# A change to a kernel

A Trainium2 kernel in raw Bass. Each change is traced through the code before it is run; then its result is given, and at the end why.

## The inputs

From the reference program:

~~~python
D_MODEL = 1024
BATCH = 1
SEQ = 1024
DEPTH = 2
DEC_BATCH = 8
DEC_SEQ = 4
PAST_LEN = 256
PAGE_SIZE = 128
N_MIXERS = 2
N_CONV_LAYERS = (DEPTH + 1) // 2
N_ATTN_LAYERS = DEPTH // 2
N_HEADS = 16
HEAD_DIM = D_MODEL // N_HEADS
CONV_WIDTH = 3
D_FF = 2816
Q_BLOCK = 128
NORM_EPS = 1e-6
SB_BIAS_MEAN = -6.0
kernel_name = "hybrid_shortconv_stickbreaking_convffn_step"
_drawn_inputs = setup_inputs
def setup_inputs(seed: int = 0) -> dict:
    key = jax.random.key(seed)
    ks = jax.random.split(key, 24)
    n_pages = PAST_LEN // PAGE_SIZE
    n_used = DEC_BATCH * n_pages
    n_pool = (5 * n_used + 3) // 4
    nrm = jax.random.normal
    f32 = jnp.float32
    d, w = D_MODEL, CONV_WIDTH
    perm = jax.random.permutation(ks[0], n_pool)[:n_used]
    page_table = perm.reshape(DEC_BATCH, n_pages).astype(jnp.int32)
    return {
        "x_prompt": nrm(ks[1], (BATCH, SEQ, d), f32),
        "x_sample": nrm(ks[2], (DEC_BATCH, DEC_SEQ, d), f32),
        "cache_k": nrm(ks[3], (N_ATTN_LAYERS, n_pool, PAGE_SIZE, N_HEADS, HEAD_DIM), f32),
        "cache_v": nrm(ks[4], (N_ATTN_LAYERS, n_pool, PAGE_SIZE, N_HEADS, HEAD_DIM), f32),
        "state_conv": nrm(ks[5], (N_CONV_LAYERS, DEC_BATCH, w - 1, d), f32),
        "state_ffn": nrm(ks[6], (DEPTH, DEC_BATCH, w - 1, D_FF), f32),
        "page_table": page_table,
        "norm_mix": 1.0 + 0.02 * nrm(ks[7], (DEPTH, d), f32),
        "norm_ffn": 1.0 + 0.02 * nrm(ks[8], (DEPTH, d), f32),
        "norm_final": 1.0 + 0.02 * nrm(ks[9], (d,), f32),
        "w_sc_in": nrm(ks[10], (N_CONV_LAYERS, d, 3 * d), f32) * d ** -0.5,
        "w_sc_dw": nrm(ks[11], (N_CONV_LAYERS, w, d), f32) * w ** -0.5,
        "w_sc_out": nrm(ks[12], (N_CONV_LAYERS, d, d), f32) * d ** -0.5,
        "w_qkv": nrm(ks[13], (N_ATTN_LAYERS, d, 3 * d), f32) * d ** -0.5,
        "w_o": nrm(ks[14], (N_ATTN_LAYERS, d, d), f32) * d ** -0.5,
        "sb_bias": SB_BIAS_MEAN + 0.5 * nrm(ks[19], (N_ATTN_LAYERS, N_HEADS), f32),
        "w_ffn_up": nrm(ks[15], (DEPTH, d, 2 * D_FF), f32) * d ** -0.5,
        "w_ffn_dw": nrm(ks[16], (DEPTH, w, D_FF), f32) * w ** -0.5,
        "b_ffn_dw": 0.01 * nrm(ks[17], (DEPTH, D_FF), f32),
        "w_ffn_down": nrm(ks[18], (DEPTH, D_FF, d), f32) * D_FF ** -0.5,
    }
def setup_inputs(seed=0):
    import zlib
    import numpy as np
    out = dict(_drawn_inputs(seed))
    spreads = {}
    factors = {'norm_final': 8.123,
     'sb_bias': 29.728,
     'b_ffn_dw': 8.0,
     'cache_k': 8.0,
     'cache_v': 8.0,
     'w_o': 8.0}
    for name, (base, spread) in spreads.items():
        noise = np.random.default_rng([zlib.crc32(name.encode()), seed]).standard_normal(out[name].shape)
        drawn = base * np.exp(spread * noise) if base else spread * noise
        out[name] = __import__('jax').numpy.asarray(drawn.astype(out[name].dtype))
    for name, factor in factors.items():
        out[name] = (out[name] * factor).astype(out[name].dtype)
    return out
~~~

## The kernel

This version passes the check below. Parts that the changes do not touch are left out, as marked.

~~~python
import concourse.bass as bass
from concourse import mybir
from contextlib import ExitStack
P = 128
D = 1024
KC = D // P
SEQ = 1024
NB, NT = 8, 4
NS = NB * NT
T = SEQ + NS
TJ = 3
TW = T // TJ
# ... lines 13 to 15 left out
H, DH = 16, 64
PAGES, PG = 2, 128
PAST = PAGES * PG
# ... lines 19 to 28 left out
RAW, SPLIT = 2, 3
# ... lines 30 to 63 left out
RING, QUAD_BANK, MEAN_BANK = 6, 6, 7
FIRST_BANK = [0, 1, 2, 3, 4, 5, 0, 1, 2]
# ... lines 66 to 70 left out
QT = SEQ // P
STEPS = QT
TILE = [QT - 1 - s for s in range(STEPS)]
WIDTH = [P * (i + 1) for i in TILE]
WIDE = [i >= 4 for i in TILE]
N_WIDE = sum(WIDE)
CHUNKS = 3 * TJ
PER_HEAD = 2 * STEPS
PER_TURN = 2 * (STEPS + N_WIDE)
PER_SECOND = 2 * N_WIDE
PER_VALUES = STEPS + N_WIDE
TURN_0, VALUES_0, FIRST_0, OUT_0 = 4, 5, 1, 1
# ... lines 83 to 94 left out
def pair_count(pair, more=None):
    if more is None:
        return lambda per, n: pair * per + n
    return lambda per, n: pair * (2 * per) + (more * per + n)
Y_BY_DVE = (0, 4, 8)
Y_BY_POOL = [KC - n for n in Y_BY_DVE]
def build(nc, x_in, weights, taps_sc, taps_ffn, state_sc, state_ffn, gains, bias_heads, bias_rows,
# ... lines 102 to 105 left out
    ds = bass.ds
    ctx = ExitStack()
    with ctx:
# ... lines 109 to 112 left out
        top = [base]
        def at(offset, name, shape, dt):
            return nc.alloc_sbuf_tensor_at(name, shape, dt, offset=offset)
        def size(shape, dt):
            n = 1
            for d in shape[1:]:
                n *= d
            return -(-n * (2 if dt == bf16 else 4) // 32) * 32
        def sb(name, shape, dt=f32):
            t = at(top[0], name, shape, dt)
            top[0] += size(shape, dt)
            assert top[0] <= base + arena, name
            return t
        x = sb("x", [P, KC, T])
        h_at = top[0]
        h_hi = sb("h_hi", [P, KC, T], f32r)
        h_lo = sb("h_lo", [P, KC, T], f32r)
        h_end = top[0]
# ... lines 131 to 134 left out
        ident = sb("ident", [P, P])
        ident_b = sb("ident_b", [P, P], bf16)
        diag_b = sb("diag_b", [P, P], bf16)
        new_b = sb("new_b", [P, NB // 2, NS], bf16)
# ... lines 139 to 145 left out
        bias_r = sb("bias_r", [P, 2])
# ... lines 147 to 150 left out
        page_row = sb("page_row", [1, NB * PAGES], i32)
        rstd = sb("rstd", [P, T])
        overlay = top[0]
        mixed = sb("mixed", [P, KC, T])
        after_mixed = top[0]
        ext = [sb(f"ext{n}", [P, T + CW - 1]) for n in range(2)]
        smp = [sb(f"smp{n}", [P, NB, CW - 1 + NT]) for n in range(2)]
        y = [sb(f"y{n}", [P, T]) for n in range(2)]
        square = [sb(f"square{n}", [P, T]) for n in range(2)]
        total = sb("total", [P, T])
        c_gate = [sb(f"c_gate{n}", [P, T]) for n in range(2)]
        new_ffn = sb("new_ffn", [P, FC, (1 + NB) * (CW - 1)])
        rstd2 = total
        quad = sb("quad", [P, TW])
        top[0] = overlay
        a_hi = sb("a_hi", [P, 2, 2, T], f32r)
        a_lo = sb("a_lo", [P, 2, 2, T], f32r)
        assert top[0] == after_mixed
        q_s = sb("q_s", [P, KC, NS])
# ... lines 170 to 179 stand in the diff
        w_second = [sb(f"w_second{h}", [P, 4, P]) for h in range(2)]
        top[0] = base
        beta = [[sb(f"beta{n}{h}", [P, SEQ]) for h in range(2)] for n in range(2)]
        keep = [sb(f"keep{h}", [P, SEQ]) for h in range(2)]
# ... lines 184 to 199 stand in the diff
        x_spill = nc.dram_tensor("x_spill", (KC, P, T), f32, kind="Internal").ap()
        bank = [ctx.enter_context(nc.psum_tensor(f"bank{n}", [P, 3 if n < 2 else 2, 512], f32)) for n in range(3)]
        out = [bank[0], bank[1]]
        spare = bank[2]
        def result(s):
            return out[s][:, :, 0:TW]
        score = [out[1][:, 0:2, :].rearrange("p a b -> p (a b)"), spare[:, :, :].rearrange("p a b -> p (a b)")]
        def prompt_block(n):
            return slice(n % TJ * TW, min((n % TJ + 1) * TW, SEQ))
        def wide(t):
            return t.rearrange("p (a b) -> p a b", a=TJ)
        def projected(n):
            return bank[n // 3][:, n % 3, 0:TW]
        def tokens(j):
# ... lines 214 to 221 stand in the diff
        def sem(name):
            return ctx.enter_context(nc.semaphore(name))
        raw_loaded = [sem(f"raw_loaded{n}") for n in range(RAW)]
        w_high = sem("w_high")
        w_split = sem("w_split")
# ... lines 227 to 235 left out
        s_o_rows = sem("s_o_rows")
        s_o_turned = sem("s_o_turned")
# ... lines 238 to 249 left out
        made = sem("made")
        x_spilled = sem("x_spilled")
        x_back = sem("x_back")
        lin_full = sem("lin_full")
        lin_taken = sem("lin_taken")
        q_copied = sem("q_copied")
        k_copied = sem("k_copied")
        qk_high = sem("qk_high")
        qk_ready = sem("qk_ready")
        v_copied = sem("v_copied")
        k_stored = sem("k_stored")
        v_stored = sem("v_stored")
        att_out = sem("att_out")
# ... lines 263 to 281 left out
        keep_done = sem("keep_done")
# ... lines 283 to 287 left out
        pv_done = sem("pv_done")
        page_k_in = [sem(f"page_k_in{n}") for n in range(4)]
        page_v_in = [sem(f"page_v_in{n}") for n in range(4)]
        page_ids = sem("page_ids")
        s_set = sem("s_set")
        s_scored = sem("s_scored")
        s_beta = sem("s_beta")
        s_keep = sem("s_keep")
        s_scan = sem("s_scan")
        s_weighed = sem("s_weighed")
        s_turned = sem("s_turned")
        s_wt = sem("s_wt")
        s_full = sem("s_full")
        s_vturned = sem("s_vturned")
        s_vnew = sem("s_vnew")
        s_out = sem("s_out")
# ... lines 304 to 308 left out
            if Y_BY_DVE[j]:
                engine.wait_ge(y_made, sum(Y_BY_DVE[:j + 1]))
        @block.sync
        def _(sp):
            def load_tile(n, slot):
# ... lines 314 to 321 stand in the diff
            for j in range(1, TJ):
                for g in range(2):
                    rows = slice(g * KC // 2, (g + 1) * KC // 2)
                    sp.dma_start(x[:, rows, tokens(j)],
                                 x_in[rows, :, tokens(j)].rearrange("f p t -> p f t")).then_inc(x_rest[j - 1][g], 16)
                if j == 1:
                    load_tile(1, 1)
            sp.dma_start(tap_sc[:, :, :], taps_sc).then_inc(consts, 16)
            sp.dma_start(st_sc[:, :, :, :], state_sc).then_inc(state_loaded, 16)
            sp.dma_start(page_row[:, :], pages).then_inc(page_ids, 16)
            sp.dma_start(tap_ffn[:, :, :], taps_ffn).then_inc(consts, 16)
            sp.dma_start(ident[:, :], ident_in).then_inc(consts, 16)
            sp.dma_start(ident_b[:, :], ident_b_in).then_inc(consts, 16)
            sp.dma_start(diag_b[:, :], mask_diag).then_inc(consts, 16)
            for n in range(2, UNROLL):
                load_tile(n, n % RAW)
            sp.dma_start(new_b[:, :, :], mask_new).then_inc(consts, 16)
            sp.dma_start(bias_h[:, 0, :], bias_heads).then_inc(consts, 16)
            sp.dma_start(bias_r[:, 0:1], bias_rows).then_inc(consts, 16)
            sp.dma_start(st_ffn[:, :, :, :], state_ffn).then_inc(state_loaded, 16)
            early = T_WO + SPLIT + 1
            assert early % UNROLL == 0
            with sp.Fori(1, early // UNROLL) as i:
# ... lines 345 to 367 stand in the diff
                    load_tile(i * UNROLL + (early + u), u % RAW)
            for n in range(rest - rest % UNROLL, rest):
                load_tile(early + n, n % RAW)
            for j in range(TJ):
                y_ready(sp, j)
                sp.dma_start(y_out[KC // 2:KC, :, tokens(j)].rearrange("f p t -> p f t"),
                             y_rows[:, KC // 2:KC, tokens(j)]).then_inc(stored, 16)
        @block.gpsimd
        def _(pool):
            def split_tile(n, slot, ring, nth):
                pool.wait_ge(raw_loaded[slot], nth * 16)
                pool.wait_ge(w_used, n + 1)
                pool.sem_inc(split_begun, 1)
# ... lines 381 to 384 left out
            pool.sem_inc(w_used, SPLIT - 1)
# ... lines 386 to 390 left out
            for j in range(TJ - 1):
                pool.wait_ge(rstd_made, TJ * 4 + j + 1)
                for f in range(Y_BY_DVE[j], KC):
                    pool.wait_ge(y_gained, sum(Y_BY_POOL[:j]) + f - Y_BY_DVE[j] + 1)
                    nc.gpsimd.tensor_tensor(y_rows[:, f, tokens(j)], y_rows[:, f, tokens(j)], rstd[:, tokens(j)],
                                            ALU.mult).then_inc(y_by_pool, 1)
        @block.tensor
        def _(pe):
            def three(o, w, c0, hi, lo, first, last, counts=False):
                mm = nc.tensor.matmul(o, w_hi[w][:, c0:c0 + P], hi, start=first, stop=False)
# ... lines 401 to 413 left out
            def linear(tile, ring, s, fill, midway=None):
                pe.wait_ge(w_split, tile + (RAW + 1))
                pe.wait_ge(taken[s], fill + 1)
                for k in range(KC):
                    for j in range(TJ):
                        mm = three(out[s][:, j, 0:TW], ring, k * P, h_hi[:, k, tokens(j)],
# ... lines 420 to 423 left out
            def first_linear(tile, s, fill, h_base):
                pe.wait_ge(w_split, tile + (RAW + 1))
                pe.wait_ge(taken[s], fill + 1)
                for j in range(TJ):
                    for k in range(KC):
                        pe.wait_ge(h_ready, h_base + j * KC + k + 1)
                        mm = three(out[s][:, j, 0:TW], tile % SPLIT, k * P, h_hi[:, k, tokens(j)],
                                   h_lo[:, k, tokens(j)], k == 0, k == KC - 1, k == j == 0)
                mm.then_inc(full[s], 1)
            def last_linear(tile, s, fill):
                pe.wait_ge(w_split, tile + (RAW + 1))
                pe.wait_ge(taken[s], fill + 1)
                for j in range(TJ):
                    for k in range(KC):
                        mm = three(out[s][:, j, 0:TW], tile % SPLIT, k * P, h_hi[:, k, tokens(j)],
# ... lines 439 to 541 left out
            def scores(count, s, par):
                i, width = TILE[s], WIDTH[s]
                pe.wait_ge(keep_done, count(PER_HEAD, 2 * s + 2))
                parts = ((q_hi, k_hi), (q_hi, k_lo), (q_lo, k_hi))
                for n0 in range(0, width, 512):
                    n1 = min(n0 + 512, width)
                    for part, (q, k) in enumerate(parts):
                        for h in range(2):
                            rows = slice(DH * h, DH * h + DH)
                            nc.tensor.matmul(score[h][:, n0:n1], q[par][rows, i * P:(i + 1) * P], k[par][rows, n0:n1],
                                             start=part == 0, stop=part == 2 and n1 < width)
                for h in range(2):
                    nc.tensor.matmul(score[h][:, width - P:width], ident_b[:, :], diag_b[:, :],
                                     start=False, stop=True).then_inc(scored, 1)
            def project(count, n, bank_n, half=None, h_base=None):
                w, j = n // TJ, n % TJ
                ring = (T_QKV + w) % SPLIT
                for k in range(KC) if half is None else range(half * KC // 2, (half + 1) * KC // 2):
# ... lines 560 to 563 left out
                    mm = three(projected(bank_n), ring, k * P, h_hi[:, k, j * TW:(j + 1) * TW],
                               h_lo[:, k, j * TW:(j + 1) * TW], k == 0, k == KC - 1, j == k == 0)
                    if k == KC - 1:
                        mm.then_inc(lin_full, 1)
            def turn(count, s, u):
                for h in range(2):
                    if u == 0:
                        pe.wait_ge(weighed, count(PER_HEAD, 2 * s + h + 2))
                    if u == 1:
                        pe.wait_ge(first_copied, count(PER_HEAD, 2 * s + h + 1 + FIRST_0))
                    elif s == 0:
                        pe.wait_ge(v_ready, count(2, 2))
                    elif WIDE[s - 1]:
                        pe.wait_ge(second_copied, count(PER_SECOND, second_done(s - 1) - 1 + h))
                    else:
                        pe.wait_ge(first_copied, count(PER_HEAD, 2 * (s - 1) + h + 1 + FIRST_0))
                    for b in blocks(s, u):
                        mm = nc.tensor.transpose(turned[h][:, (b - 4 * u) * P:(b - 4 * u + 1) * P],
                                                 beta[s % 2][h][:, b * P:(b + 1) * P], ident[:, :])
                    mm.then_inc(turn_done, 1)
            def turn_v(count):
                pe.wait_ge(lin_taken, count(CHUNKS, CHUNKS))
                pe.wait_ge(first_copied, count(PER_HEAD, FIRST_0))
                for b in range(QT):
# ... lines 588 to 597 stand in the diff
                        pe.wait_ge(att_out, count(2, 1 + OUT_0))
                else:
                    pe.wait_ge(second_copied, count(PER_SECOND, second_done(s)))
                w = (w_first, w_second)[u]
                for b in blocks(s, u):
                    for h in range(2):
                        cols = slice(DH * h, DH * h + DH)
                        mm = nc.tensor.matmul(attended[cols, i % 4 * P:(i % 4 + 1) * P], v_rows[:, b, cols],
                                              w[h][:, b - 4 * u, :], start=b == 0, stop=b == i)
                mm.then_inc(pv_done, 1)
            def attend(count, after, par):
                for s in range(STEPS):
                    if s + 1 < STEPS:
                        scores(count, s + 1, par)
                    elif after is not None:
                        pe.wait_ge(qk_ready, after(2 * TJ, 2 * TJ))
                        scores(after, 0, 1 - par)
# ... lines 615 to 618 left out
                    if after is not None:
                        pe.wait_ge(lin_taken, after(CHUNKS, s))
# ... lines 621 to 624 left out
                    if after is not None:
                        if s == STEPS - 1:
                            pe.wait_ge(lin_taken, after(CHUNKS, STEPS))
# ... lines 628 to 630 left out
                    values(count, s, 0)
                    if WIDE[s]:
                        turn(count, s, 1)
            first = pair_count(0)
            for n in range(CHUNKS):
                if n < RING:
                    pe.wait_ge(block_taken, TAKEN_FFN0 + BLOCKS - RING + n + 1)
                else:
                    pe.wait_ge(lin_taken, n - RING + 1)
# ... lines 640 to 643 left out
                if n == 1:
                    fold_mean(2, 2)
                if n == 2 * TJ:
                    pe.wait_ge(qk_ready, 2 * TJ)
# ... lines 648 to 722 stand in the diff
            fold_mean(4, 2)
        @block.scalar
        def _(act):
            def act_op(o, i, func=ACT.Copy, **kw):
                return nc.scalar.activation(o, i, func, **kw)
# ... lines 728 to 730 left out
            act.sem_inc(convolved, 2)
            def high(nth, f, j):
                act_op(h_hi[:, f, tokens(j)], x[:, f, tokens(j)], scale=gain[:, nth, f:f + 1]).then_inc(h_high, 1)
            def square_block(nth, f, j, nth_square):
                if nth_square >= 2:
                    act.wait_ge(summed, SUM_BASE[nth] + nth_square - 1)
                act_op(square[f % 2][:, tokens(j)], x[:, f, tokens(j)], ACT.Square).then_inc(squared, 1)
            def square_in_ring(nth, c):
                if c >= SQUARE_RING:
                    act.wait_ge(quads, QUADS * (nth // 4) + (c - SQUARE_RING) // 4 + 1)
                act_op(square_of(c), x[:, c % KC, tokens(c // KC)], ACT.Square).then_inc(squared, 1)
            def copy_sums(nth, j):
# ... lines 743 to 745 left out
                act_op(quad[:, :], projected(QUAD_BANK)).then_inc(quad_copied, 1)
            def root(nth, j, n):
                act.wait_ge(mean_full, TJ * nth + j + 1)
                act_op(total[:, tokens(j)], projected(n), ACT.Sqrt, bias=eps[:, 0:1]).then_inc(root_made, 1)
# ... lines 750 to 814 left out
            def split_mixed(ready):
                for j in range(TJ):
                    for f in range(KC):
                        ready(f, j)
                        act_op(h_hi[:, f, tokens(j)], mixed[:, f, tokens(j)]).then_inc(h_high, 1)
# ... lines 820 to 904 left out
            def store_v(count):
                act.wait_ge(lin_taken, count(CHUNKS, CHUNKS))
                act.dma_start(v_out[ds(count(1, 0), 1), :, :].rearrange("o p t -> p (o t)"),
                              v_t[:, :]).then_inc(v_stored, 16)
                new_tokens(count, v_s, v_t, v_copied)
            def sigmoids(count, s, par):
                for h in range(2):
                    width = WIDTH[s]
                    act.wait_ge(scored, count(PER_HEAD, 2 * s + h + 1))
                    before = s - 2
                    act.wait_ge(turn_done, count(PER_TURN, turns(before, int(WIDE[before]), h) + TURN_0))
                    act_op(beta[s % 2][h][:, 0:width], score[h][:, 0:width], ACT.Sigmoid,
                           bias=bias_pair[par][:, 0, h:h + 1]).then_inc(beta_done, 1)
                    act.wait_ge(scanned, count(PER_HEAD, 2 * s + h + 1))
                    act_op(keep[h][:, 0:width], score[h][:, 0:width], ACT.Sigmoid, scale=-1.0,
                           bias=bias_pair[par][:, 1, h:h + 1]).then_inc(keep_done, 1)
            def copy_first(count, s):
                n = len(blocks(s, 0))
                act.wait_ge(pv_done, count(PER_VALUES, values_done(s - 1, 0) + VALUES_0))
                for h in range(2):
                    act.wait_ge(turn_done, count(PER_TURN, turns(s, 0, h) + TURN_0))
                    act_op(w_first[h][:, 0:n, :].rearrange("p a b -> p (a b)"),
                           turned[h][:, 0:n * P]).then_inc(first_copied, 1)
            def take_attended(count, s, u, half):
                act.wait_ge(pv_done, count(PER_VALUES, values_done(s, u) + VALUES_0))
                act_op(mixed[:, ds(count(1, 0), 1), 512 * half:512 * half + 512].rearrange("p o t -> p (o t)"),
                       attended).then_inc(att_out, 1)
            def attend(count, after, par):
                for s in range(STEPS):
# ... lines 934 to 946 left out
                    if s == 4:
                        if after is None:
                            act.wait_ge(k_stored, 16 * KC + 16)
                        take_attended(count, 3, 1, 1)
                    copy_first(count, s)
                    if s == STEPS - 1:
                        take_attended(count, s, 0, 0)
            for f in range(KC):
                act.dma_start(x_spill[f, :, :], x[:, f, :]).then_inc(x_spilled, 16)
            first = pair_count(0)
# ... lines 957 to 961 left out
            bias_of(first, 0)
            act.wait_ge(x_spilled, 16 * KC)
            sigmoids(first, 0, 0)
            with act.Fori(0, (KC - 2) // 2) as i:
# ... lines 966 to 991 stand in the diff
            final_norm()
            for j in range(TJ):
                y_ready(act, j)
                act.dma_start(y_out[0:KC // 2, :, tokens(j)].rearrange("f p t -> p f t"),
                              y_rows[:, 0:KC // 2, tokens(j)]).then_inc(stored, 16)
            act.wait_ge(stored, 16 * (3 + 2 * TJ))
            act.wait_ge(k_stored, 16 * KC + 16)
            act.wait_ge(v_stored, 16 * KC)
        @block.vector
        def _(dve):
            V = nc.vector
            for s in range(2):
                dve.sem_inc(taken[s], 1)
            dve.sem_inc(scanned, 2)
            dve.sem_inc(keep_done, 2)
            dve.sem_inc(k_stored, 16)
            dve.sem_inc(k_copied, 1)
            dve.sem_inc(q_copied, 1)
            dve.sem_inc(turn_done, TURN_0)
# ... lines 1011 to 1017 stand in the diff
            V.memset(eps[:, :], EPS).then_inc(made, 1)
            V.memset(fold[:, :], 1.0 / 32).then_inc(made, 1)
            for n in range(2):
                V.memset(ext[n][:, 0:CW - 1], 0.0).then_inc(made, 1)
            def low(nth, f, j):
                dve.wait_ge(h_high, H_BASE[nth] + KC * j + f + 1)
                V.scalar_tensor_tensor(h_lo[:, f, tokens(j)], x[:, f, tokens(j)], gain[:, nth, f:f + 1],
                                       h_hi[:, f, tokens(j)].bitcast(f32), ALU.mult, ALU.subtract).then_inc(h_ready, 1)
# ... lines 1026 to 1092 left out
            def split_mixed(h_base, j):
                for f in range(KC):
                    dve.wait_ge(h_high, h_base + KC * j + f + 1)
                    V.tensor_tensor(h_lo[:, f, tokens(j)], mixed[:, f, tokens(j)], h_hi[:, f, tokens(j)].bitcast(f32),
                                    ALU.subtract).then_inc(h_ready, 1)
# ... lines 1098 to 1201 left out
            def take(count, n, par, reuse):
# ... lines 1203 to 1215 left out
                bank_n = 0 if reuse is not None else FIRST_BANK[n]
# ... lines 1217 to 1229 left out
            def copy_second(count, s):
                n = len(blocks(s, 1))
                dve.wait_ge(pv_done, count(PER_VALUES, values_done(s - 1 if s else 3 - STEPS, 1) + VALUES_0))
                for h in range(2):
                    dve.wait_ge(turn_done, count(PER_TURN, turns(s, 1, h) + TURN_0))
                    V.tensor_copy(w_second[h][:, 0:n, :].rearrange("p a b -> p (a b)"),
                                  turned[h][:, 0:n * P]).then_inc(second_copied, 1)
            def copy_v(count):
                dve.wait_ge(v_turned, count(1, 1))
                for n in range(2):
                    V.tensor_copy(v_rows[:, 4 * n:4 * n + 4, :].rearrange("p a b -> p (a b)"),
                                  turned[n]).then_inc(v_ready, 1)
            def weigh(count, s, h):
                n, width, w = 2 * s + h, WIDTH[s], beta[s % 2][h]
                dve.wait_ge(beta_done, count(PER_HEAD, n + 1))
                dve.wait_ge(keep_done, count(PER_HEAD, n + 3))
                dve.wait_ge(weighed, count(PER_HEAD, n + 1))
                back = keep[h][:, width - 1:0:-1]
                V.tensor_tensor_scan(prod[:, width - 1:0:-1], back, back, 1.0,
                                     ALU.mult, ALU.bypass).then_inc(scanned, 1)
                dve.wait_ge(scanned, count(PER_HEAD, n + 3))
                V.tensor_tensor(w[:, 0:width - 1], w[:, 0:width - 1], prod[:, 1:width],
                                ALU.mult).then_inc(weighed, 1)
            def attend(count, after, par):
                for s in range(STEPS):
# ... lines 1255 to 1265 left out
                    elif after is not None:
                        take(after, s, 1 - par, count)
                        weigh(after, 0, 0)
                        take(after, s + 1, 1 - par, count)
            first = pair_count(0)
# ... lines 1271 to 1277 left out
            for n in range(2, CHUNKS - 2):
                take(first, n, 0, None)
                low_qk(first, n - 2, 0)
            low_qk(first, 2 * TJ - 1, 0)
            weigh(first, 0, 0)
            for n in range(CHUNKS - 2, CHUNKS):
                take(first, n, 0, None)
            with dve.Fori(0, (KC - 2) // 2) as i:
# ... lines 1286 to 1307 stand in the diff
                last.then_inc(s_set, 1)
            def sample_weigh(bp):
                dve.wait_ge(s_beta, bp + 1)
# ... lines 1311 to 1350 stand in the diff
            norm_of_projection(3, "wo", B_WO)
            ffn(1)
            final_norm()
def kernel(**inputs):
    import numpy as np
# ... lines 1356 to 1359 left out
    def by_features(v):
        v = v.reshape(v.shape[:-1] + (v.shape[-1] // P, P))
        return np.moveaxis(np.moveaxis(v, -1, 0), -1, 1)
    def tiles(w, order):
        k, n = w.shape
        t = w.reshape(k // P, P, n // P, P).transpose(2, 1, 0, 3).reshape(n // P, P, k)
        return t[order]
    tokens = np.concatenate([a["x_prompt"].reshape(SEQ, D), a["x_sample"].reshape(NS, D)])
# ... lines 1368 to 1370 left out
    def ffn(layer):
# ... lines 1372 to 1374 left out
        rows = [up[0:4]]
# ... lines 1376 to 1423 left out
    v_p, v_s = by_tokens(got["v_out"])
# ... lines 1425 to 1434 left out
~~~

## The check

Each version is built for the chip and then run in the instruction-level simulator with its race detector on. The run must end, and the outputs must be finite and agree with the reference within bounds. A version can fail by a data race, a semaphore race, a deadlock, NaN or inf, wrong values, a read of memory that it has not written, or a refusal by the build. The simulator fills memory that was never written with NaN and refuses most reads of bytes that still belong to an earlier tile.

## Change 1, to the kernel above

~~~diff
--- before.py
+++ after.py
@@ -170,10 +170,9 @@
         k_s = sb("k_s", [P, KC, NS])
         v_s = sb("v_s", [P, KC, NS])
         after_s = top[0]
-        q_hi = [sb(f"q_hi{n}", [P, SEQ], f32r) for n in range(2)]
-        q_lo = [sb(f"q_lo{n}", [P, SEQ], f32r) for n in range(2)]
-        k_hi = [sb(f"k_hi{n}", [P, SEQ], f32r) for n in range(2)]
-        k_lo = [sb(f"k_lo{n}", [P, SEQ], f32r) for n in range(2)]
+        sample_at = top[0]
+        q_hi, q_lo, k_hi, k_lo = zip(*([sb(f"{name}{n}", [P, SEQ], f32r) for name in ("q_hi", "q_lo", "k_hi", "k_lo")]
+                                       for n in range(2)), strict=True)
         q_t = v_t = sb("v_t", [P, T])
         k_t = mixed[:, KC - 1, :]
         v_rows = sb("v_rows", [P, QT, P])
@@ -184,16 +183,13 @@
         prod = sb("prod", [P, SEQ])
         w_first = [sb(f"w_first{h}", [P, 4, P]) for h in range(2)]
         assert top[0] <= h_at
-        top[0] = h_at
-        page_k = [sb(f"page_k{n}", [P, KC, PAGES, PG]) for n in range(4)]
-        page_v = [sb(f"page_v{n}", [P, PAGES, D]) for n in range(4)]
-        assert top[0] <= h_end
-        top[0] = after_s
-        q_rows = [sb(f"q_rows{n}", [P, KC * (P + 2 * NT)]) for n in range(2)]
+        pages_at = [at(h_at, "pages_hi", [P, KC, T], f32), at(h_at + size([P, KC, T], f32), "pages_lo", [P, KC, T], f32)]
+        top[0] = sample_at
+        q_rows = sb("q_rows", [P, KC * (P + 2 * NT)])
         v_new = sb("v_new", [NS, D])
-        o_rows = [sb(f"o_rows{n}", [P, D // 2]) for n in range(2)]
-        beta_s = [sb(f"beta_s{n}", [P, PAST + NS]) for n in range(2)]
-        keep_s = [sb(f"keep_s{n}", [P, PAST + NS]) for n in range(2)]
+        o_rows = sb("o_rows", [P, D // 2])
+        beta_s = sb("beta_s", [P, PAST + NS])
+        keep_s = sb("keep_s", [P, PAST + NS])
         prod_s = sb("prod_s", [P, PAST + NS])
         w_ts = sb("w_ts", [P, PAGES + 1, P])
         y_rows = at(h_at, "y_rows", [P, KC, T], f32)
@@ -214,8 +210,12 @@
             return slice(j * TW, (j + 1) * TW)
         turned = [out[0][:, 2, :], out[1][:, 2, :]]
         attended = out[0][:, 1, :]
-        o_s = [out[0][:, n, :] for n in range(2)]
-        o_turned = [spare[:, n, :] for n in range(2)]
+        sample_bank = out[0][:, 0, :]
+        def page_k(n):
+            return pages_at[n // 2][:, :, 2 * PG * (n % 2):2 * PG * (n % 2) + 2 * PG]
+        def page_v(n, g):
+            c = 4 * (n % 2) + 2 * g
+            return pages_at[n // 2][:, c:c + 2, 512:1024]
         def square_of(c):
             n = c % SQUARE_RING
             return (square + c_gate)[n // TJ][:, tokens(n % TJ)]
@@ -314,8 +314,6 @@
                 sp.wait_ge(w_split, n + 1)
                 sp.dma_start(raw[slot][:, :], weights[ds(n, 1), :, :].rearrange("o p n -> p (o n)")).then_inc(raw_loaded[slot], 16)
             sp.sem_inc(w_split, RAW)
-            sp.sem_inc(s_scored, 2)
-            sp.sem_inc(s_full, 2)
             load_tile(0, 0)
             for f in range(1, KC, 2):
                 sp.dma_start(x[:, f, tokens(0)], x_in[f, :, tokens(0)]).then_inc(x_loaded[f], 16)
@@ -345,23 +343,33 @@
                 for u in range(UNROLL):
                     load_tile(i * UNROLL + u, u % RAW)
             sp.wait_ge(page_ids, 16)
-            sp.wait_ge(lin_taken, CHUNKS * KC)
-            with sp.Fori(0, 2) as i:
-                for pair in range(2):
-                    def page(n, g):
-                        return sp.value_load(page_row[0:1, ds(i * 8 + n * PAGES + g, 1)],
-                                             min_val=0, max_val=cache_k.shape[0] - 1)
-                    ids = [page(n, g) for n in (2 * pair, 2 * pair + 1) for g in range(PAGES)]
-                    sp.wait_ge(s_scored, i * 2 + (pair + 1))
-                    for n in (2 * pair, 2 * pair + 1):
-                        for g in range(PAGES):
-                            sp.dma_start(page_k[n][:, :, g, :],
-                                         cache_k[ds(ids[n % 2 * PAGES + g], 1), :, :, :].rearrange("o p c t -> p (o c) t")).then_inc(page_k_in[n], 16)
-                    sp.wait_ge(s_full, i * 2 + (pair + 1))
-                    for n in (2 * pair, 2 * pair + 1):
-                        for g in range(PAGES):
-                            sp.dma_start(page_v[n][:, g, :],
-                                         cache_v[ds(ids[n % 2 * PAGES + g], 1), :, :].rearrange("o p n -> p (o n)")).then_inc(page_v_in[n], 16)
+            def page(n, g):
+                return sp.value_load(page_row[0:1, n * PAGES + g:n * PAGES + g + 1],
+                                     min_val=0, max_val=cache_k.shape[0] - 1)
+            for bp in range(NB // 2):
+                ids = [page(n, g) for n in (2 * bp, 2 * bp + 1) for g in range(PAGES)]
+                if bp == 0:
+                    sp.wait_ge(lin_taken, CHUNKS * KC - 1)
+                if bp >= 2:
+                    sp.wait_ge(s_scored, bp - 1)
+                for b in range(2):
+                    n = 2 * (bp % 2) + b
+                    for g in range(PAGES):
+                        sp.dma_start(page_k(n)[:, :, g * PG:(g + 1) * PG],
+                                     cache_k[ds(ids[2 * b + g], 1), :, :, :].rearrange("o p c t -> p (o c) t")).then_inc(page_k_in[n], 16)
+                if bp == 0:
+                    sp.wait_ge(lin_taken, CHUNKS * KC)
+                if bp >= 2:
+                    sp.wait_ge(s_full, bp - 1)
+                for b in range(2):
+                    n = 2 * (bp % 2) + b
+                    for g in range(PAGES):
+                        sp.dma_start(page_v(n, g), cache_v[ds(ids[2 * b + g], 1), :, :].rearrange("o p (a n) -> p (o a) n", a=2)
+                                     ).then_inc(page_v_in[n], 16)
+            sp.wait_ge(x_spilled, 16 * KC)
+            sp.wait_ge(pv_done, PER_VALUES * KC + VALUES_0)
+            for f in range(KC):
+                sp.dma_start(x[:, f, :], x_spill[f, :, :]).then_inc(x_back, 16)
             rest = N_TILES - early
             with sp.Fori(0, rest // UNROLL) as i:
                 for u in range(UNROLL):
@@ -588,10 +596,12 @@
                     mm = nc.tensor.transpose(turned[b // 4][:, b % 4 * P:(b % 4 + 1) * P],
                                              v_t[:, b * P:(b + 1) * P], ident[:, :])
                 mm.then_inc(v_turned, 1)
-            def values(count, s, u):
+            def values(count, s, u, new_values=False):
                 i = TILE[s]
                 if u == 0:
                     pe.wait_ge(first_copied, count(PER_HEAD, 2 * s + 2 + FIRST_0))
+                    if new_values and s == 0:
+                        pe.wait_ge(s_vnew, 2)
                     if s == 0:
                         pe.wait_ge(att_out, count(2, OUT_0))
                     elif s == 4:
@@ -648,75 +658,86 @@
                     scores(first, 0, 0)
             for pair in range(KC - 1):
                 attend(pair_count(pair), pair_count(pair + 1), pair % 2)
-            attend(pair_count(KC - 1), None, 1)
-            pe.wait_ge(att_out, 2 * KC + OUT_0)
-            pe.wait_ge(keep_done, PER_HEAD * KC + 2)
-            pe.wait_ge(v_copied, KC)
-            for c in range(KC):
-                mm = nc.tensor.transpose(score[1][0:NS, c * P:(c + 1) * P], v_s[:, c, :], ident[:, :])
-            mm.then_inc(s_vturned, 1)
+            def turn_new():
+                pe.wait_ge(v_copied, KC)
+                pe.wait_ge(att_out, 2 * (KC - 1) + OUT_0)
+                for c in range(KC):
+                    to = (sample_bank, attended)[c // 4]
+                    mm = nc.tensor.transpose(to[0:NS, c % 4 * P:(c % 4 + 1) * P], v_s[:, c, :], ident[:, :])
+                mm.then_inc(s_vturned, 1)
             def sample_scores(bp):
+                if bp:
+                    pe.wait_ge(s_out, bp)
+                else:
+                    pe.wait_ge(s_vnew, 1)
                 pe.wait_ge(s_set, bp + 1)
-                bank_s = out[1][:, bp % 2, :]
                 for b in range(2):
                     pe.wait_ge(page_k_in[2 * (bp % 2) + b], (bp // 2 + 1) * 32)
                 for cc in range(KC // 2):
                     for b in range(2):
                         for g in range(2):
                             c, r = cc + g * KC // 2, 64 * b + 32 * g
-                            nc.tensor.matmul(bank_s[r:r + 32, 0:PAST], q_rows[bp % 2][:, c * P + r:c * P + r + 32],
-                                             page_k[2 * (bp % 2) + b][:, c, :, :].rearrange("p g t -> p (g t)"),
+                            nc.tensor.matmul(sample_bank[r:r + 32, 0:PAST], q_rows[:, c * P + r:c * P + r + 32],
+                                             page_k(2 * (bp % 2) + b)[:, c, :],
                                              start=cc == 0, stop=cc == KC // 2 - 1, skip_group_check=True)
                 for cc in range(KC // 2):
                     for b in range(2):
                         for g in range(2):
                             c, r = cc + g * KC // 2, 64 * b + 32 * g
-                            nc.tensor.matmul(bank_s[r:r + 32, PAST:PAST + NS], q_rows[bp % 2][:, c * P + r:c * P + r + 32],
+                            nc.tensor.matmul(sample_bank[r:r + 32, PAST:PAST + NS], q_rows[:, c * P + r:c * P + r + 32],
                                              k_s[:, c, :], start=cc == 0, stop=False, skip_group_check=True)
-                nc.tensor.matmul(bank_s[:, PAST:PAST + NS], ident_b[:, :], new_b[:, bp, :], start=False,
+                nc.tensor.matmul(sample_bank[:, PAST:PAST + NS], ident_b[:, :], new_b[:, bp, :], start=False,
                                  stop=True, skip_group_check=True).then_inc(s_scored, 1)
             def sample_turn(bp):
                 pe.wait_ge(s_weighed, bp + 1)
-                w = beta_s[bp % 2]
                 for g in range(PAGES):
-                    nc.tensor.transpose(out[1][:, 2, g * P:(g + 1) * P], w[:, g * P:(g + 1) * P], ident[:, :])
-                nc.tensor.transpose(out[1][0:NS, 2, PAST:PAST + P], w[:, PAST:PAST + NS],
+                    nc.tensor.transpose(sample_bank[:, g * P:(g + 1) * P], beta_s[:, g * P:(g + 1) * P], ident[:, :])
+                nc.tensor.transpose(sample_bank[0:NS, PAST:PAST + P], beta_s[:, PAST:PAST + NS],
                                     ident[:, :]).then_inc(s_turned, 1)
             def sample_values(bp):
                 pe.wait_ge(s_wt, bp + 1)
-                if bp >= 2:
-                    pe.wait_ge(s_o_rows, bp - 1)
                 for r in range(0, P, 32):
                     g = r // 32 % 2
-                    nc.tensor.matmul(o_s[bp % 2][r:r + 32, :], w_ts[0:NS, PAGES, r:r + 32],
+                    nc.tensor.matmul(sample_bank[r:r + 32, :], w_ts[0:NS, PAGES, r:r + 32],
                                      v_new[:, 512 * g:512 * g + 512], start=True, stop=False, skip_group_check=True)
                 for b in range(2):
                     pe.wait_ge(page_v_in[2 * (bp % 2) + b], (bp // 2 + 1) * 32)
                 for page in range(PAGES):
                     for r in range(0, P, 32):
                         b, g = r // 64, r // 32 % 2
-                        mm = nc.tensor.matmul(o_s[bp % 2][r:r + 32, :], w_ts[:, page, r:r + 32],
-                                              page_v[2 * (bp % 2) + b][:, page, 512 * g:512 * g + 512], start=False,
+                        mm = nc.tensor.matmul(sample_bank[r:r + 32, :], w_ts[:, page, r:r + 32],
+                                              page_v(2 * (bp % 2) + b, page)[:, g, :], start=False,
                                               stop=page == PAGES - 1, skip_group_check=True)
                 mm.then_inc(s_full, 1)
             def sample_out(bp):
                 pe.wait_ge(s_o_rows, bp + 1)
-                pe.wait_ge(s_out, max(bp, 1))
                 for cc in range(KC // 2):
-                    mm = nc.tensor.transpose(o_turned[bp % 2][:, cc * P:(cc + 1) * P],
-                                             o_rows[bp % 2][:, cc * P:(cc + 1) * P], ident[:, :])
+                    mm = nc.tensor.transpose(sample_bank[:, cc * P:(cc + 1) * P], o_rows[:, cc * P:(cc + 1) * P], ident[:, :])
                 mm.then_inc(s_o_turned, 1)
-            sample_scores(0)
-            pe.wait_ge(s_vnew, 1)
-            for bp in range(NB // 2):
-                if bp + 1 < NB // 2:
-                    sample_scores(bp + 1)
-                if bp:
-                    sample_out(bp - 1)
-                sample_turn(bp)
-                sample_values(bp)
-            sample_out(NB // 2 - 1)
-            pe.wait_ge(s_out, NB // 2 + 1)
+            def attend_last(count):
+                for s in range(STEPS):
+                    bp = s // 2
+                    if s + 1 < STEPS:
+                        scores(count, s + 1, 1)
+                    if s == 0:
+                        turn_v(count)
+                        turn_new()
+                    elif WIDE[s - 1]:
+                        values(count, s - 1, 1)
+                    if s % 2:
+                        sample_turn(bp)
+                    elif s:
+                        sample_out(bp - 1)
+                    turn(count, s, 0)
+                    if s % 2:
+                        sample_values(bp)
+                    else:
+                        sample_scores(bp)
+                    values(count, s, 0, True)
+                    if WIDE[s]:
+                        turn(count, s, 1)
+                sample_out(NB // 2 - 1)
+            attend_last(pair_count(KC - 1))
             tiles_of("wo", T_WO, H_WO)
             ffn(1)
             sum_four(4, QUADS - 1)
@@ -966,26 +987,59 @@
                 for q in range(2):
                     attend(pair_count(i, q), pair_count(i, q + 1), q)
             attend(pair_count(KC - 2), pair_count(KC - 1), 0)
-            attend(pair_count(KC - 1), None, 1)
-            for f in range(KC):
-                act.dma_start(x[:, f, :], x_spill[f, :, :]).then_inc(x_back, 16)
+            def copy_new():
+                act.wait_ge(s_vturned, 1)
+                for n, bank_n in enumerate((sample_bank, attended)):
+                    act_op(v_new[:, 512 * n:512 * n + 512], bank_n[0:NS, :]).then_inc(s_vnew, 1)
             def sample_sigmoids(bp):
-                act.wait_ge(s_scored, bp + 3)
-                z = out[1][:, bp % 2, 0:PAST + NS]
-                act_op(beta_s[bp % 2][:, :], z, ACT.Sigmoid, bias=bias_r[:, 0:1]).then_inc(s_beta, 1)
-                act_op(keep_s[bp % 2][:, :], z, ACT.Sigmoid, scale=-1.0, bias=bias_r[:, 1:2]).then_inc(s_keep, 1)
+                act.wait_ge(s_scored, bp + 1)
+                if bp:
+                    act.wait_ge(s_turned, bp)
+                z = sample_bank[:, 0:PAST + NS]
+                act_op(beta_s[:, :], z, ACT.Sigmoid, bias=bias_r[:, 0:1]).then_inc(s_beta, 1)
+                act_op(keep_s[:, :], z, ACT.Sigmoid, scale=-1.0, bias=bias_r[:, 1:2]).then_inc(s_keep, 1)
+            def sample_copy(bp):
+                act.wait_ge(s_turned, bp + 1)
+                if bp:
+                    act.wait_ge(s_full, bp)
+                act_op(w_ts[:, 0:PAGES, :].rearrange("p a b -> p (a b)"), sample_bank[:, 0:PAST])
+                act_op(w_ts[0:NS, PAGES, :], sample_bank[0:NS, PAST:PAST + P]).then_inc(s_wt, 1)
             def sample_rows(bp):
-                act.wait_ge(s_full, bp + 3)
-                if bp >= 2:
-                    act.wait_ge(s_o_turned, bp - 1)
-                act_op(o_rows[bp % 2][:, :], o_s[bp % 2]).then_inc(s_o_rows, 1)
-            sample_sigmoids(0)
-            for bp in range(NB // 2):
-                if bp + 1 < NB // 2:
-                    sample_sigmoids(bp + 1)
-                sample_rows(bp)
-            act.wait_ge(s_out, NB // 2 + 1)
-            split_mixed(lambda f, j: None)
+                act.wait_ge(s_full, bp + 1)
+                if bp:
+                    act.wait_ge(s_o_turned, bp)
+                act_op(o_rows[:, :], sample_bank).then_inc(s_o_rows, 1)
+            def attend_last(count):
+                for s in range(STEPS):
+                    bp = s // 2
+                    if s == 0:
+                        store_v(count)
+                    if s + 1 < STEPS:
+                        sigmoids(count, s + 1, 1)
+                    if s == 0:
+                        copy_new()
+                    if s == 4:
+                        act.wait_ge(k_stored, 16 * KC + 16)
+                        take_attended(count, 3, 1, 1)
+                    if s % 2:
+                        sample_copy(bp)
+                    copy_first(count, s)
+                    if s % 2:
+                        sample_rows(bp)
+                    else:
+                        sample_sigmoids(bp)
+                take_attended(count, STEPS - 1, 0, 0)
+            attend_last(pair_count(KC - 1))
+            def attended_all(f, j):
+                if f == 0:
+                    if j == 0:
+                        act.wait_ge(s_scored, NB // 2)
+                        act.wait_ge(att_out, 2 * KC + OUT_0)
+                    if j == 1:
+                        act.wait_ge(s_full, NB // 2)
+                    if j == 2:
+                        act.wait_ge(s_out, NB // 2)
+            split_mixed(attended_all)
             norm_of_projection(3, "wo", B_WO)
             act.preload_act_table(ACT.Silu)
             ffn(1)
@@ -1011,7 +1065,6 @@
             dve.sem_inc(pv_done, VALUES_0)
             dve.sem_inc(first_copied, FIRST_0)
             dve.sem_inc(att_out, OUT_0)
-            dve.sem_inc(s_out, 1)
             dve.sem_inc(a_ready, 2)
             dve.sem_inc(weighed, 1)
             V.memset(mean[:, :], 1.0 / D).then_inc(made, 1)
@@ -1286,22 +1339,14 @@
                 for q in range(2):
                     attend(pair_count(i, q), pair_count(i, q + 1), q)
             attend(pair_count(KC - 2), pair_count(KC - 1), 0)
-            attend(pair_count(KC - 1), None, 1)
-            dve.wait_ge(pv_done, PER_VALUES * KC + VALUES_0)
-            dve.wait_ge(q_copied, KC + 1)
-            dve.wait_ge(k_copied, KC + 1)
-            dve.wait_ge(v_copied, KC)
-            dve.wait_ge(k_stored, 16 * KC + 16)
-            dve.wait_ge(v_stored, 16 * KC)
-            for n in range(2):
-                V.memset(q_rows[n][:, :], 0.0).then_inc(made, 1)
-            dve.wait_ge(made, 7)
             def sample_q(bp):
-                if bp >= 2:
-                    dve.wait_ge(s_scored, bp + 1)
+                if bp:
+                    dve.wait_ge(s_scored, bp)
+                else:
+                    dve.wait_ge(q_copied, KC + 1)
                 for h in range(2):
                     rows = slice(DH * h, DH * h + DH)
-                    o = q_rows[bp % 2][rows, :].rearrange("p (c r) -> p c r", c=KC)[:, :, 0:P]
+                    o = q_rows[rows, :].rearrange("p (c r) -> p c r", c=KC)[:, :, 0:P]
                     o = o.rearrange("p c (b r) -> p c b r", b=2)[:, :, :, h * NT:(h + 1) * NT]
                     q = q_s[rows, :, bp * 2 * NT:(bp + 1) * 2 * NT].rearrange("p c (b t) -> p c b t", b=2)
                     last = V.tensor_copy(o, q)
@@ -1311,40 +1356,48 @@
                 dve.wait_ge(s_keep, bp + 1)
                 if bp:
                     dve.wait_ge(s_weighed, bp)
-                n, w, back = PAST + NS, beta_s[bp % 2], keep_s[bp % 2][:, PAST + NS - 1:0:-1]
+                n, back = PAST + NS, keep_s[:, PAST + NS - 1:0:-1]
                 V.tensor_tensor_scan(prod_s[:, n - 1:0:-1], back, back, 1.0, ALU.mult, ALU.bypass).then_inc(s_scan, 1)
                 dve.wait_ge(s_scan, bp + 1)
-                V.tensor_tensor(w[:, 0:n - 1], w[:, 0:n - 1], prod_s[:, 1:n], ALU.mult).then_inc(s_weighed, 1)
-            def sample_copy(bp):
-                dve.wait_ge(s_turned, bp + 1)
-                V.tensor_copy(w_ts[:, 0:PAGES, :].rearrange("p a b -> p (a b)"), out[1][:, 2, 0:PAST])
-                V.tensor_copy(w_ts[0:NS, PAGES, :], out[1][0:NS, 2, PAST:PAST + P]).then_inc(s_wt, 1)
+                V.tensor_tensor(beta_s[:, 0:n - 1], beta_s[:, 0:n - 1], prod_s[:, 1:n], ALU.mult).then_inc(s_weighed, 1)
             def sample_take(bp):
                 dve.wait_ge(s_o_turned, bp + 1)
                 for h in range(2):
                     rows = slice(DH * h, DH * h + DH)
                     o = mixed[rows, :, SEQ + bp * 2 * NT:SEQ + (bp + 1) * 2 * NT].rearrange("p (g c) (b t) -> p c b g t", g=2, b=2)
-                    r = o_turned[bp % 2][rows, :].rearrange("p (c b g r) -> p c b g r", c=KC // 2, b=2, g=2)
+                    r = sample_bank[rows, :].rearrange("p (c b g r) -> p c b g r", c=KC // 2, b=2, g=2)
                     for c in range(KC // 2):
                         last = V.tensor_copy(o[:, c, :, :, :], r[:, c, :, :, 8 * c + 4 * h:8 * c + 4 * h + NT])
                 last.then_inc(s_out, 1)
-            sample_q(0)
-            dve.wait_ge(s_vturned, 1)
-            V.tensor_copy(v_new[:, :], score[1][0:NS, :]).then_inc(s_vnew, 1)
-            sample_q(1)
-            sample_weigh(0)
-            for bp in range(NB // 2):
-                sample_copy(bp)
-                if bp + 2 < NB // 2:
-                    sample_q(bp + 2)
-                if bp + 1 < NB // 2:
-                    sample_weigh(bp + 1)
-                if bp:
-                    sample_take(bp - 1)
-            sample_take(NB // 2 - 1)
+            def attend_last(count):
+                V.memset(q_rows[:, :], 0.0).then_inc(made, 1)
+                dve.wait_ge(k_stored, 16 * KC + 16)
+                for s in range(STEPS):
+                    bp = s // 2
+                    if s and WIDE[s - 1]:
+                        copy_second(count, s - 1)
+                    weigh(count, s, 1)
+                    if s == 0:
+                        copy_v(count)
+                        dve.wait_ge(made, 6)
+                        sample_q(0)
+                    elif s % 2 == 0:
+                        sample_take(bp - 1)
+                        sample_q(bp)
+                    if s + 1 < STEPS:
+                        weigh(count, s + 1, 0)
+                    if s % 2 == 0:
+                        sample_weigh(bp)
+                sample_take(NB // 2 - 1)
+            attend_last(pair_count(KC - 1))
+            dve.wait_ge(pv_done, PER_VALUES * KC + VALUES_0)
+            dve.wait_ge(k_copied, KC + 1)
+            dve.wait_ge(v_copied, KC)
+            dve.wait_ge(k_stored, 16 * KC + 16)
+            dve.wait_ge(v_stored, 16 * KC)
             for n in range(2):
                 V.memset(ext[n][:, 0:CW - 1], 0.0).then_inc(made, 1)
-            dve.wait_ge(made, 9)
+            dve.wait_ge(made, 8)
             for j in range(TJ):
                 split_mixed(H_WO, j)
             dve.wait_ge(x_back, 16 * KC)
~~~

### Trace

1. Hunks in order.
 - Split tensors are laid out set by set: q_hi0, q_lo0, k_hi0, k_lo0, then set 1.
 - Pages become windows in two [P, KC, T] fp32 tensors over h_hi and h_lo. The sample tensors become single and start at `sample_at`.
 - All sample PSUM work moves to `sample_bank` (bank 0 of `out[0]`), and `turn_new` also uses `attended`.
 - SP loses the seeds of `s_scored` and `s_full`. It unrolls the page loads over four bp and takes over the x reload.
 - `values` gains a wait on `s_vnew`.
 - PE, ACT and DVE get `attend_last`, which interleaves the sample with pair 7.
 - ACT gets `copy_new`, `sample_copy` and `attended_all`.
 - DVE loses the `s_out` seed, and its `made` counts change.

2. Space. Set 0 is 4 × 4096 = 16384 bytes per partition. The sample tensors are q_rows 8·136·4 = 4352, v_new 4096, o_rows 2048, beta_s, keep_s and prod_s 3·1152 = 3456, and w_ts 1536. The sum is 15488, so all lie inside set 0. Pair 7 runs with par 1 and reads set 1. The generator is unpacked fully by `zip(*...)`, giving tuples (set 0, set 1).

3. Is set 0 still read when DVE runs `V.memset(q_rows[:, :], 0.0)`? Its last reader is PE scores(pair 6, s=7). DVE has already run `weigh(after, 0, 0)`, which waits for `beta_done` of pair 7. ACT gives that after `scored`, and that follows pair 6's matmuls; matmuls complete in program order. The same chain covers v_new, beta_s and the rest.

4. Page windows. `page_k(n)` takes columns 0:512 in two halves of 256. `page_v(n, g)` takes columns 512:1024 of chunks c:c+2, with c = 0, 2, 4, 6 for (n%2, g). Disjoint. The source `"o p (a n) -> p (o a) n"` is [128, 2, 512], as is the destination. PE reads `page_v(..., page)[:, g, :]`, features 512g onward, which match `v_new[:, 512 * g:...]`.

5. Do the page loads race with the last projection? `project` reads columns j·352 to (j+1)·352. lin_taken ≥ 71 means V chunk j=1 is complete, leaving j=2 with columns 704:1056. K writes 0:512, disjoint. V pages wait for 72, when chunk j=2 is complete too. The body of `take` is partly left out, but the chunk order is printed by `w, j = n // TJ, n % TJ`.

6. Page reuse. At bp=2 slots 0 and 1 return: K waits s_scored ≥ 1 and V waits s_full ≥ 1. At bp=3 both need 2. Each `page_k_in[n]` gets 32 per use, and PE waits 32 for bp 0, 1 and 64 for bp 2, 3. New increments start only after PE has seen the previous 32, so no count is filled by another transfer.

7. `sample_bank` in the first trip. Its previous use is the projections. `turn_v` waits lin_taken 72, then `turn_new` writes chunks 0..3 there and 4..7 in `attended`, waiting att_out ≥ 15, the value after pair 6's last take. ACT copies both halves, s_vnew 1 then 2. `sample_scores(0)` waits for 1, which frees `sample_bank`. `values(count, 0, 0, True)` waits for 2 before it writes `attended`.

8. Middle trips, bp=1. sample_scores(1) needs s_out ≥ 1 (DVE finished reading) and s_set ≥ 2. sample_turn needs s_weighed, which follows s_keep, so both ACT reads are over. sample_values needs s_wt, after two ACT copies in a strict FIFO. sample_out needs s_o_rows. Every change of owner of the bank has a wait.
 - beta_s is rewritten after `s_turned` bp, and keep_s is covered by the same chain.
 - w_ts waits `s_full` bp, o_rows waits `s_o_turned` bp, and q_rows waits `s_scored` bp.

9. Can the three queues lock?
 - s=0: PE does scores(1), turn_v, turn_new, turn(0,0), sample_scores(0), values(0,0), turn(0,1). ACT does store_v, sigmoids(1), copy_new, copy_first(0), sample_sigmoids(0). DVE does weigh(0,1), copy_v, sample_q(0), weigh(1,0), sample_weigh(0). The scan needed by sigmoids(1) for h=1 is DVE's first item. turn_new's v_copied is ACT's first.
 - s=1: values(0,1) needs copy_second(0), next on DVE. sample_copy(0) follows sigmoids(2), which needs weigh(1,1), reachable. copy_first(1) needs turn(1,0), issued before sample_values(0).
 - s=2: sample_take(0) needs sample_out(0), which needs ACT's sample_rows(0) from s=1. turn(2,0) needs weigh(2,1), before the take on DVE.
 - s=4: take_attended(3,1,1) needs values(3,1), issued earlier by PE.
 - s=7: sample_turn(3), turn(7,0), sample_values(3), values(7,0), sample_out(3), matched by sample_copy, copy_first, sample_rows and then the last take. No cycle.

10. Does the removal of the early k_copied wait expose k_s or k_t? PE reads k_s in sample_scores(0) after v_copied ≥ 8. `store_v` shows the copy to v_s on ACT. The lines that copy K are left out. If they are on ACT before V, FIFO order covers both k_s and the later sample_take over `mixed[:, KC-1, 1024:]`. The K store itself is covered by DVE's `k_stored` wait.

11. Counts. `made` is 5 from the start, 6 with q_rows, 8 with the two ext memsets, and the waits are 6 and 8. s_scored, s_full and s_out end at 4, and every wait on them is at most 4.

12. Handover to wo. ACT writes h_hi columns 0:352 after s_scored = 4 and att_out = 17. Columns 352:704, the first that reach V pages, wait for s_full = 4. Block 2 waits for s_out = 4 because `mixed` holds the sample tokens there. PE's first wo matmul waits `h_ready`, which DVE gives only after its last sample_take, so `sample_bank` is free. ext[1] begins 4256 bytes after `mixed`, inside q_rows; DVE has by then waited on s_o_turned = 4, after the last scores.

13. x reload. beta, keep, prod and w_first lie under x. SP waits for the full pv_done; the last values(7,0) follows every turn, scan and copy_first. Later weight loads sit behind this on SP, but tiles up to `early` are already loaded, and attention needs none beyond. DVE waits for x_back.

14. Operands. ACT reads and PE writes PSUM in fp32; DMA touches only SBUF and DRAM. Sixteen static value_loads replace eight in a loop; the Trainium skill does not say how many registers the build allows.

15. No printed line gives a fault. The riskiest access is the K page load over h_hi while the last projection still runs, closed by `sp.wait_ge(lin_taken, CHUNKS * KC - 1)` with disjoint columns. The unseen K copy remains the chief doubt. The forecast is that the version passes.

Verdict before the run: it passes the check (chance of passing: 80 in 100).

### Result

The version passed the check.

## Why change 1 passed

A near version failed with a data race:

~~~text
RaceCondition: Single-core race (core 0)
WRITE(mixed_81) without proper synchronization with prior op READ(mixed_81) that updates k_stored to 144, but this WRITE only waited on k_stored >= 128. The prior op is SDMA packets on HWDGE queue of Activation (qActDynamicHW) engines 0,1,2,3,4,5,6,7,8,9,10,11,12,13,14,15 (#29 on engine 0).
Prior Instruction I-19680 : ACT DMACopy wait:S[lin_taken]>=66 out=[dt.float32@k_out_set+946176:[[1056, 128], [1, 1056]]] in=[dt.float32@mixed_81_set+7392:[[8448, 128], [1, 1056]]] queue=qActDynamicHW mode=Copy oob_is_err=True cce_op=AluOpType.bypass single_packet=False ant_dge_precooked=True  update:S[k_stored]+=16
[cut]
~~~

From that version to this one:

~~~diff
--- before.py
+++ after.py
@@ -1033,4 +1033,7 @@
             def attended_all(f, j):
                 if f == 0:
+                    if j == 0:
+                        act.wait_ge(s_scored, NB // 2)
+                        act.wait_ge(att_out, 2 * KC + OUT_0)
                     if j == 1:
                         act.wait_ge(s_full, NB // 2)
@@ -1369,4 +1372,5 @@
             def attend_last(count):
                 V.memset(q_rows[:, :], 0.0).then_inc(made, 1)
+                dve.wait_ge(k_stored, 16 * KC + 16)
                 for s in range(STEPS):
                     bp = s // 2
~~~

The place most easily broken is the K row. `k_t = mixed[:, KC - 1, :]` is the source of pair 7's K store, while `sample_take` writes `mixed[rows, :, SEQ + ...]`, which includes chunk 7. The take now runs inside `attend_last`, from s = 2, where the old kernel ran it after `attend`, behind its own `dve.wait_ge(k_stored, 16 * KC + 16)`.

The value is 144: a seed of 16 plus eight stores of 16. In this version the same wait stands at the head of DVE's `attend_last`, so pair 7's store has finished reading before any sample write to `mixed`.

The near version lacked it. It also lacked the two ACT waits at `j == 0` in `attended_all`; they guard `split_mixed`, which reads `mixed` and does not write it, so they do not bear on this race. Its message names a DMA on Activation's queue that reads the `mixed` allocation at element 7392 = 7·1056, writes `k_out` at 946176 = 7·128·1056, and lifts `k_stored` to 144. The WRITE had waited only for 128, the value after pair 6's store. The printed message does not name the writer; it is likely `sample_take(0)`, since ACT's `take_attended` at s = 4 waits for 144 itself.

The deciding rule comes from the message and from the Trainium skill's DMA page: a DMA's semaphore shows it to be done only when it has reached that DMA's full increment.

On a chip. No chip run of this version is shown, and a pass in the simulator leaves that open.

The trace in hindsight. The forecast was right. Step 10 decided it: "The K store itself is covered by DVE's `k_stored` wait", though it never counted 144 against 128. Step 15 ranked the K page load over `h_hi` as the riskiest access; the near run shows a race at the K row instead. Step 9's search for a cycle left out the new `k_stored` wait, which precedes `weigh(count, 0, 1)`. Step 10 rested on left-out lines for the K copy, and step 5 partly on the left-out body of `take`. The pass settles for the checker the K copy's order, step 9's omission and step 14's question whether sixteen `value_load` calls build.

To carry over. When writes move earlier into a loop, list the waits that stood in front of their old place, and check that a DMA still reading the same bytes is awaited to its last full count, not the previous pair's.
